# A change to a kernel

A Trainium2 kernel in raw Bass. Each change is traced through the code before it is run; then its result is given, and at the end why.

## The inputs

From the reference program:

~~~python
D_MODEL = 1024
BATCH = 1
SEQ = 1024
DEPTH = 2
CHUNK = 64
N_EVEN = (DEPTH + 1) // 2
N_ODD = DEPTH // 2
RMS_EPS = 1e-6
L2_EPS = 1e-6
F32 = jnp.float32
BRANCH_WIDTH = D_MODEL // 2
MIX_WIDTH = 2 * BRANCH_WIDTH
GDN_HEAD_DIM = 128
GDN_HEADS = BRANCH_WIDTH // GDN_HEAD_DIM
GDN_CONV = 4
SWA_HEAD_DIM = 64
SWA_Q_HEADS = BRANCH_WIDTH // SWA_HEAD_DIM
SWA_KV_HEADS = SWA_Q_HEADS // 4
SWA_KV_WIDTH = SWA_KV_HEADS * SWA_HEAD_DIM
SWA_WINDOW = 128
SWA_WINDOW_CHUNKS = SWA_WINDOW // CHUNK
REL_BUCKETS = 32
REL_MAX_DIST = SWA_WINDOW
S5_GROUP = 16
S5_GROUPS = BRANCH_WIDTH // S5_GROUP
S5_STATE = 64
RWKV_HEAD_DIM = 64
RWKV_HEADS = BRANCH_WIDTH // RWKV_HEAD_DIM
RWKV_DECAY_LORA = 64
RWKV_A_LORA = 64
RWKV_GN_EPS = 64e-5
RWKV_SHIFT_WIDTH = 3 * BRANCH_WIDTH + RWKV_DECAY_LORA + RWKV_A_LORA
EVEN_SIZES = (3 * BRANCH_WIDTH, GDN_HEADS, GDN_HEADS, BRANCH_WIDTH, BRANCH_WIDTH, SWA_KV_WIDTH, SWA_KV_WIDTH, BRANCH_WIDTH)
EVEN_COLS = sum(EVEN_SIZES)
~~~

The reference program's inputs, by name, type and shape:

~~~text
x: float32 [1, 1024, 1024]
even_norm: float32 [1, 1024]
even_w_in: float32 [1, 1024, 3336]
gdn_conv_w: float32 [1, 4, 1536]
gdn_a_log: float32 [1, 4]
gdn_dt_bias: float32 [1, 4]
gdn_out_norm: float32 [1, 128]
swa_q_norm: float32 [1, 64]
swa_k_norm: float32 [1, 64]
swa_sinks: float32 [1, 8]
even_w_out: float32 [1, 1024, 1024]
rel_bias: float32 [32, 8]
odd_norm: float32 [1, 1024]
odd_w_in: float32 [1, 1024, 3200]
s5_lambda_re: float32 [1, 32, 64]
s5_lambda_im: float32 [1, 32, 64]
s5_log_step: float32 [1, 32]
s5_b_re: float32 [1, 32, 64, 16]
s5_b_im: float32 [1, 32, 64, 16]
s5_c_re: float32 [1, 32, 16, 64]
s5_c_im: float32 [1, 32, 16, 64]
s5_d: float32 [1, 512]
s5_w_glu: float32 [1, 512, 1024]
rwkv_mu: float32 [1, 1664]
rwkv_w0: float32 [1, 512]
rwkv_w2: float32 [1, 64, 512]
rwkv_a0: float32 [1, 512]
rwkv_a2: float32 [1, 64, 512]
rwkv_k_k: float32 [1, 512]
rwkv_k_a: float32 [1, 512]
rwkv_r_k: float32 [1, 8, 64]
rwkv_ln_w: float32 [1, 512]
rwkv_ln_b: float32 [1, 512]
odd_w_out: float32 [1, 1024, 1024]
~~~

## The kernel

This version passes the check below. Parts that the changes do not touch are left out, as marked.

~~~python
from contextlib import ExitStack
import math
import numpy as np
import concourse.bass as bass
from concourse import mybir
F32 = mybir.dt.float32
F32R = mybir.dt.float32r
I32 = mybir.dt.int32
ALU = mybir.AluOpType
ACT = mybir.ActivationFunctionType
AX = mybir.AxisListType.X
D, T, P = 1024, 1024, 128
KT = D // P
NT = T // P
W = D // 2
WB = W // P
HG = 4
# ... lines 18 to 24 left out
C_ID, C_ONE, C_ONE2 = 0, 128, 256
# ... lines 26 to 28 left out
C_SUM = C_START + 1024
C_SUM2 = C_SUM + 63
# ... lines 31 to 37 stand in the diff
    c[:, C_ID:C_ID + P] = j == i
    c[:, C_ONE:C_ONE + P] = 1
# ... lines 40 to 54 left out
    for at, n, scale, eps in ((0, 8, 1, 64 * RMS_EPS), (8, 2, 1 / 64, RMS_EPS), (10, 4, 128, 128 * L2_EPS), (14, 4, 1, L2_EPS)):
        for q in range(4):
            c[32 * q + at:32 * q + at + n, C_PARAM], c[32 * q + at:32 * q + at + n, C_PARAM + 1] = scale, eps
    c[:, C_PARAM + 2], c[:, C_PARAM + 3] = 1 / 128, RMS_EPS
# ... lines 59 to 64 stand in the diff
        self.nc, self.ctx = nc, ctx
        self.taken = []
# ... lines 67 to 71 left out
        self.ps = ctx.enter_context(nc.psum_tensor("banks", [P, 8, 512], F32))
    def sem(self, name, kept=False):
        handle = self.nc.alloc_semaphore(name=name)
        if not kept:
            self.taken.append(handle)
        return handle
# ... lines 78 to 89 left out
    def rounded(self, name, col, shape):
        t = self.nc.alloc_sbuf_tensor_at(name, [P, int(np.prod(shape))], F32R, offset=self.base + 4 * col)
        v = t[:, :]
        if len(shape) == 2:
            v = v.rearrange("p (a b) -> p a b", b=shape[1])
        return v
    def at(self, col, shape, rows=(0, P)):
        n = int(np.prod(shape))
        (lo, area), = [(lo, area) for lo, hi, area in self.areas if lo <= col and col + n <= hi]
        v = area[rows[0]:rows[1], col - lo:col - lo + n]
        if len(shape) == 1:
            return v
        names = "abcd"[:len(shape)]
        return v.rearrange(f"p ({' '.join(names)}) -> p {' '.join(names)}", **{x: s for x, s in zip(names[1:], shape[1:])})
A_CST = 0
A_TABLE = 2400
A_EARLY = 2592
A_MISC = 3200
A_BIG = 4224
A_F = [20608 + 4096 * i for i in range(7)]
A_T = 49280
# ... lines 111 to 115 left out
        self.eng, self.sem, self.n = eng, sem, 0
# ... lines 117 to 120 left out
def bc(ap, n):
    p, a = ap.shape
    return ap.rearrange("p (a o) -> p a o", o=1).to_broadcast([p, a, n])
def three_passes(nc, out, w, x, start, stop):
    nc.tensor.matmul(out, w[0], x[1], start=start, stop=False)
    nc.tensor.matmul(out, w[1], x[0], start=False, stop=False)
    return nc.tensor.matmul(out, w[0], x[0], start=False, stop=stop)
def norm_transpose(co, tag, src, gain, ahead, first=None, kept=None, stored=()):
    nc = co.nc
    xh, xl = co.xt
# ... lines 131 to 139 left out
    ident = co.at(A_CST + C_ID, (P,))
    loaded = [co.sem(f"{tag}_loaded{i}") for i in range(deep)]
    gained, summed, squared, rooted, inverted, scaled, turned, gained_x, high, low_even, low_odd, one_hot = (
# ... lines 143 to 145 left out
    with nc.Block() as block:
# ... lines 147 to 164 left out
        def _(act):
# ... lines 166 to 177 left out
            for i in range(NT):
                if i >= rated:
                    if i + 1 < NT:
                        square(i + 1)
                    act.wait_ge(squared, i + 1 - rated)
                    nc.scalar.activation(sd[:, i:i + 1], ss[:, i:i + 1], ACT.Sqrt).then_inc(rooted, 1)
# ... lines 184 to 186 left out
            high_part(2 * NT - 2)
            high_part(2 * NT - 1)
# ... lines 189 to 194 stand in the diff
                dve.wait_ge(turned, n + 1)
                if n >= 4:
                    dve.wait_ge((low_even, low_odd)[n % 2], n // 2 - 1)
                nc.vector.tensor_tensor(tmp[n % 4], co.ps[:, n % 8, :].rearrange("p (k t) -> p k t", t=P),
                                        bc(gn[:, 4 * (n % 2):4 * (n % 2) + 4], P), ALU.mult).then_inc(gained_x, 1)
            def low_part(n):
                dve.wait_ge(high, n + 1)
                nc.vector.tensor_tensor(part(xl, n), tmp[n % 4], part(xh, n).bitcast(F32), ALU.subtract).then_inc(low_odd, 1)
            dve.wait_ge(gained, 16)
            for i in range(NT):
                if i >= rated:
                    dve.wait_ge(summed, i + 1 - rated)
# ... lines 207 to 245 left out
def project_ahead(co, tag, w, blocks, small=None):
    co.weights_in = [co.sem(f"{tag}_w{i}") for i in range(3)]
    co.small_in = co.sem(f"{tag}_small_in")
# ... lines 249 to 298 left out
def project(co, tag, w, blocks, conv_w=None, small=None, mu=None, also=None, beside=None, glu=None):
    nc = co.nc
    xh, xl = co.xt
# ... lines 302 to 304 left out
    RAW = T + 4
    raw = [co.at(A_T + RAW * i, (RAW,)) for i in range(2)]
# ... lines 307 to 316 stand in the diff
    if glu is not None:
        gates_made = co.sem(f"{tag}_gates_made")
    if conv_w is not None:
        cw_half = co.sem(f"{tag}_cw_half")
    small_out = None
    if small is not None:
        small_high, small_low, small_done, small_taken, small_turned, small_out = (
            co.sem(f"{tag}_{x}") for x in ("small_high", "small_low", "small_done", "small_taken", "small_turned", "small_out"))
    NB = len(blocks)
    slot_no, conv_no, post_no, spill_no, evac_no, glu_no = {}, {}, {}, {}, {}, {}
    for n, (_, kind, _) in enumerate(blocks):
# ... lines 328 to 339 left out
    co.u_spilled, co.finished, co.small_out = spilled, finished, small_out
    co.convolved = convolved
    tmp_of = lambda n: tmp[0 if n in glu_no else post_no.get(n, 0) % 2]
    with nc.Block() as block:
# ... lines 344 to 365 left out
        def _(pe):
            aside = Beside(beside, "tensor", pe)
            if small is not None:
# ... lines 369 to 382 stand in the diff
                    pe.wait_ge(evacuated, evac_no[n - 2] + 1)
                if n in glu_no:
# ... lines 385 to 414 left out
        def _(pool):
            aside = Beside(beside, "gpsimd", pool)
            for r in raw:
# ... lines 418 to 424 stand in the diff
                nc.gpsimd.tensor_tensor(wl[n % 2], wr[n % NW], wh[n % 2].bitcast(F32), ALU.subtract).then_inc(low, 1)
                aside.upto(n)
            aside.upto(NB)
        @block.scalar
        def _(act):
            def high_part(n):
                act.wait_ge(loaded[n % NW], weights[n])
                if n >= 2:
                    act.wait_ge(multiplied, n - 1)
                nc.scalar.activation(wh[n % 2], wr[n % NW], ACT.Copy).then_inc(high, 1)
# ... lines 435 to 440 left out
            def free_slot(n):
                before = by_slot.get(slot_no.get(n, 0) - 2)
                if before in conv_no:
                    act.wait_ge(convolved, conv_no[before] + 1)
                elif before in spill_no:
# ... lines 446 to 459 stand in the diff
                    act.wait_ge(small_turned, 1)
                    nc.scalar.activation(small[2], co.ps[:, 6, 0:NT * 8].rearrange("p (t n) -> p t n", t=NT), ACT.Copy).then_inc(small_out, 1)
# ... lines 462 to 503 left out
        def _(dve):
# ... lines 505 to 514 left out
            for n, (col, kind, dst) in enumerate(blocks):
# ... lines 516 to 529 left out
                if n in post_no:
# ... lines 531 to 540 left out
                                                       ALU.mult, ALU.mult).then_inc(finished, 1)
                    else:
# ... lines 543 to 549 stand in the diff
    sq = [co.at(A_T + 1024 * i, (T,)) for i in range(3)]
    rows = co.at(A_T + 2048, (Q,))
    high, low = co.row_parts
    scale, eps = (co.at(A_CST + C_PARAM + 2 * params + i, (1,)) for i in range(2))
    first_row = np.cumsum([0] + [P // item[1] for item in items]).tolist()
    hot, pairs = co.hot_r, co.pairs_r
    own_quarter = co.at(A_CST + C_QUARTER, (4,))
    quarters = [(slice(R * q, R * q + R), slice(Q * q, Q * q + Q)) for q in range(4)]
# ... lines 558 to 564 stand in the diff
        if fetch or ahead:
            @block.sync
            def _(sp):
                for dst, src, sem in ahead:
                    sp.dma_start(dst, src).then_inc(sem, 16)
                if late is not None:
                    sp.dma_start(*late).then_inc(late_in, 16)
                for dst, src in fetch:
                    sp.dma_start(dst, src).then_inc(fetched, 16)
                if fetch:
                    sp.wait_ge(fetched, 16 * len(fetch))
# ... lines 576 to 595 left out
        def _(pe):
# ... lines 597 to 603 left out
            pe.wait_ge(low_r, 4)
            for n, item in enumerate(items):
                if n >= 3:
                    pe.wait_ge(normed, n - 2)
                r = first_row[n]
                for h in range(2):
                    out = co.ps[:, 2 + 2 * (n % 3) + h, :]
                    spreader = pairs[:, r // 2, :] if item[1] == 64 else hot[:, r:r + 1].to_broadcast([P, P])
                    nc.tensor.matmul(out, spreader, low[:, hs[h]], start=True, stop=False)
                    last = nc.tensor.matmul(out, spreader, high[:, hs[h]], start=False, stop=True)
                last.then_inc(spread, 1)
# ... lines 615 to 620 stand in the diff
            for q, (_, of) in enumerate(quarters):
                dve.wait_ge(high_r, q + 1)
                nc.vector.scalar_tensor_tensor(low[:, of], rows, own_quarter[:, q:q + 1], high[:, of].bitcast(F32), ALU.mult, ALU.subtract).then_inc(low_r, 1)
            for n, (x, group, gain, gate) in enumerate(items):
                dve.wait_ge(spread, n + 1)
# ... lines 626 to 628 left out
                nc.vector.scalar_tensor_tensor(v, v, gain, co.ps[:, 2 + 2 * (n % 3):4 + 2 * (n % 3), :], ALU.mult, ALU.mult).then_inc(normed, 1)
# ... lines 630 to 632 left out
def diagonal_blocks(nc, dst, store, first, b):
    rows = slice(32 * b, 32 * b + 32)
    return nc.scalar.activation(dst[rows, first:first + 4, :], store[rows, first:first + 4, 32 * b:32 * b + 32], ACT.Copy)
def invert(co, tag, store, at, first_bank=0, four=False, pace=lambda t: t, paces={}, ready=None, free=None):
# ... lines 637 to 645 left out
    bank = lambda rows, i, s: co.ps[rows, i, :].rearrange("p (m s) -> p m s", s=s)
# ... lines 647 to 665 left out
        link = Chain(dve, chain)
# ... lines 667 to 801 left out
def gdn_invert(co):
# ... lines 803 to 806 left out
    own = program["scalar"]
    def scalar(act):
        yield from own(act)
        yield 23.5
# ... lines 811 to 816 stand in the diff
def gdn_front(co, a_log, dt_bias):
    nc = co.nc
    k = co.at(A_F[1], (HG, T))
    N, Q, ROW = NT * HG, T // 4, 14
    ba = co.at(A_MISC + 192, (NT, 2 * HG))
    beta, g, gc, egc, ktl, egl, nbe = (co.at(at, (N,)) for at in gdn_views())
    dtb, alog = co.at(A_MISC + 480, (HG,)), co.at(A_MISC + 484, (HG,))
# ... lines 824 to 829 stand in the diff
    rows = co.at(A_F[3] + 3072, (Q,))
    high, low = (co.rounded(f"k_rows_{n}", A_F[3] + 1024 * i, (T,)) for i, n in enumerate(("hi", "lo")))
    scale, eps = (co.at(A_CST + C_PARAM + i, (1,)) for i in range(2))
    own_quarter = co.at(A_CST + C_QUARTER, (4,))
    quarters = [(slice(32 * q, 32 * q + 32), slice(Q * q, Q * q + Q)) for q in range(4)]
    n_st = co.at(A_F[4], (N, P))
    blocks = co.at(GDN_INVERT["blocks"], (N, 32))
    decay, scored = ([co.at(A_F[3] + 1024 + 1024 * i + 512 * c, (HG, P)) for c in range(2)] for i in range(2))
# ... lines 838 to 846 stand in the diff
        sp.dma_start(dtb, dt_bias.rearrange("(o h) -> o h", o=1).to_broadcast([P, HG])).then_inc(loaded, 16)
        sp.dma_start(alog, a_log.rearrange("(o h) -> o h", o=1).to_broadcast([P, HG])).then_inc(loaded, 16)
    def scalar(act):
        def square(n):
            act.wait_ge(co.finished, n + 1)
            if n >= 3:
                act.wait_ge(summed, n - 2)
            nc.scalar.activation(sq[n % 3], k[:, n, :], ACT.Square).then_inc(squared, 1)
        def slices(c):
            act.wait_ge(n_made, c + 2)
            for b in range(4):
                own = slice(32 * b, 32 * b + 32)
# ... lines 859 to 880 left out
        for q, (_, of) in enumerate(quarters):
# ... lines 882 to 901 left out
    def tensor(pe):
        for n in range(HG):
            yield n + 2
            pe.wait_ge(squared, n + 1)
            for own, of in quarters:
                last = nc.tensor.matmul(co.ps[own, 4, 0:Q], co.at(A_CST + C_SUM + 31 - ROW - n, (32,)), sq[n % 3][:, of], start=n == 0, stop=n == HG - 1)
            last.then_inc(summed, 1)
        yield 7
# ... lines 910 to 920 stand in the diff
                out, hs = co.ps[:, 4 + 2 * (n % 2) + h, :], slice(512 * h, 512 * h + 512)
                spreader = co.hot_r[:, ROW + n:ROW + n + 1].to_broadcast([P, P])
                nc.tensor.matmul(out, spreader, low[:, hs], start=True, stop=False)
                last = nc.tensor.matmul(out, spreader, high[:, hs], start=False, stop=True)
            last.then_inc(spread, 1)
        for c in range(NT):
            yield 10 + 0.5 * c
            ct = slice(c * P, (c + 1) * P)
            if c == 0:
                pe.wait_ge(normed, HG)
# ... lines 931 to 941 stand in the diff
    def vector(dve):
        link = Chain(dve, dch)
        yield 2
        dve.wait_ge(loaded, 32)
        dve.wait_ge(co.small_out, 1)
        link(nc.vector.tensor_tensor(v3(soft[:, 0, :]), ba[:, :, HG:2 * HG], per_head(dtb), ALU.add))
        nc.vector.tensor_scalar(v3(soft[:, 1, :]), ba[:, :, 0:HG], -1.0, None, ALU.mult).then_inc(on_dve, 1)
        yield 4
        dve.wait_ge(on_act, 4)
        link(nc.vector.tensor_scalar(beta, beta, 0.5, 0.5, ALU.mult, ALU.add))
        nc.vector.tensor_scalar(part, part, 1.0, None, ALU.add).then_inc(on_dve, 1)
        yield 6
        dve.wait_ge(rooted, 1)
        nc.vector.reciprocal(rows, rows).then_inc(inverted, 1)
        dve.wait_ge(on_act, 5)
        link(nc.vector.scalar_tensor_tensor(soft, soft, 0.0, part, ALU.max, ALU.add))
        link(nc.vector.tensor_scalar(log_beta, soft[:, 1, :], -1.0, None, ALU.mult))
        nc.vector.scalar_tensor_tensor(v3(g), v3(soft[:, 0, :]), -1.0, per_head(alog), ALU.mult, ALU.mult).then_inc(on_dve, 1)
        yield 7
        dve.wait_ge(on_pe, 2)
# ... lines 962 to 967 stand in the diff
        for n in range(HG):
            yield 8 + n // 2
            dve.wait_ge(spread, n + 1)
            v = k[:, n, :].rearrange("p (h t) -> p h t", h=2)
            nc.vector.tensor_tensor(v, v, co.ps[:, 4 + 2 * (n % 2):6 + 2 * (n % 2), :], ALU.mult).then_inc(normed, 1)
        yield 9.5
        dve.wait_ge(on_act, 6)
        link(nc.vector.scalar_tensor_tensor(nbe, beta, -1.0, egc, ALU.mult, ALU.mult))
        for c in range(NT):
            yield 10 + c // 2
            dve.wait_ge(decayed, c + 1)
            dve.wait_ge(products, c + 1)
            link(nc.vector.tensor_tensor(scored[c % 2], bank(6 + c % 2), decay[c % 2], ALU.mult))
            nc.vector.tensor_tensor(n_st[:, c * HG:(c + 1) * HG, :], scored[c % 2], strict, ALU.mult).then_inc(n_made, 1)
    return dict(sync=sync, scalar=scalar, tensor=tensor, vector=vector)
# ... lines 983 to 994 stand in the diff
    first_half = lambda pair: co.ps[:, pair, 0:256].rearrange("p (h t) -> p h t", h=2)
    second_half = lambda pair: co.ps[:, pair, 256:512].rearrange("p (h t) -> p h t", h=2)
    cumulated, turned_k, turned_v, products, clipped, decayed, grown, masked, q_scaled, k_out, v_out, qkd = (
        co.sem(f"gdn_{x}") for x in ("cumulated", "turned_k", "turned_v", "products", "clipped", "decayed", "grown", "masked", "q_scaled", "k_out", "v_out", "qkd"))
# ... lines 999 to 1001 left out
    def gpsimd(pool):
        yield -9
        nc.gpsimd.memset(S, 0.0).then_inc(zeroed, 1)
# ... lines 1005 to 1013 left out
    def tensor(pe):
        for c in range(-1, NT):
            ct, nt = slice(c * P, (c + 1) * P), slice((c + 1) * P, (c + 2) * P)
            if c >= 0:
# ... lines 1018 to 1028 left out
                for n, pair, heads in pairs(c):
                    pe.wait_ge(resid, 2 * (n + 1))
                    for j, h in enumerate(heads):
                        last = nc.tensor.matmul(second_half(pair)[:, j, :], n_st[:, c * HG + h, :], R[:, h, :], start=True, stop=True)
                    last.then_inc(vn_made, 1)
            if c + 1 < NT:
# ... lines 1035 to 1044 stand in the diff
                    last = nc.tensor.transpose(bank(3)[:, h, :], k[:, h, nt], ident)
                last.then_inc(turned_k, 1)
# ... lines 1047 to 1128 left out
def bias_beside(co, rel_bias, early):
# ... lines 1130 to 1133 left out
    co.skew = nc.dram_tensor("bias_by_query", (heads, 64 * 192), F32, kind="Internal").ap()
    tabled, hotted, tabulated, skewed = (co.sem(f"bias_{x}") for x in ("tabled", "hotted", "tabulated", "skewed"))
    def sync(sp):
# ... lines 1137 to 1145 left out
        sp.dma_start(co.skew.rearrange("a (q x) -> a q x", x=192),
                     table.rearrange("a (o x) -> a o x", o=1).to_broadcast([heads, 64, 192])).then_inc(skewed, 16)
# ... lines 1148 to 1151 left out
    def tensor(pe):
        yield 3
        pe.wait_ge(tabled, 16)
        nc.tensor.matmul(co.ps[0:heads, 7, 0:192], rb, co.at(A_CST + C_HOT, (192,), (0, 32)), start=True, stop=True).then_inc(hotted, 1)
    def vector(dve):
        yield 4
        dve.wait_ge(hotted, 1)
# ... lines 1159 to 1168 stand in the diff
    kd, vw, bias, bias0 = swa_views(co)
    kb, vbp = co.at(A_BIG + 1088, (T,)), co.at(A_BIG, (T + 64,))
    qb = co.at(A_F[3], (WB, T))
    sink, no_sink = co.at(A_MISC + 564, (WB,)), co.at(A_MISC + 696, (WB,))
# ... lines 1173 to 1179 stand in the diff
    sunk = co.sem("swp_sunk")
    scored, added, maxed, inverted, powered, normed, turned, pt_out, mixed, gated, dch = (
        co.sem(f"swa_{x}") for x in ("scored", "added", "maxed", "inverted", "powered", "normed", "turned", "pt_out", "mixed", "gated", "dch"))
# ... lines 1183 to 1185 left out
    def sync(sp):
        yield -9
        for h in range(2):
            sp.dma_start(kd[64 * h:64 * h + 64, 1 - h, 64:], kb[64 - 64 * h:128 - 64 * h, :]).then_inc(moved, 16)
# ... lines 1190 to 1195 left out
        for to, src, sem in ahead:
# ... lines 1197 to 1205 left out
    def tensor(pe):
# ... lines 1207 to 1211 left out
        for n in range(-1, steps + 1):
# ... lines 1213 to 1225 left out
            if n + 1 < steps:
# ... lines 1227 to 1236 left out
                for c in range(C):
                    for b in range(WB):
                        m = C * (n + 1) + c
                        for h in range(2):
                            own = slice(64 * h, 64 * h + 64)
# ... lines 1242 to 1253 left out
        link = Chain(dve, dch)
# ... lines 1255 to 1318 left out
def delta_norm(co, x, gain, gate):
    nc = co.nc
    Q, N = T // 4, WB
# ... lines 1322 to 1324 left out
    rows = co.at(here, (Q,))
# ... lines 1326 to 1328 left out
    squared, summed, rooted, inverted, high_r, low_r, spread, gated = (
        co.sem(f"eo_{n}") for n in ("squared", "summed", "rooted", "inverted", "high_r", "low_r", "spread", "gated"))
    co.delta_normed = normed = co.sem("eo_normed")
# ... lines 1332 to 1340 left out
        for q, (_, of) in enumerate(quarters):
# ... lines 1342 to 1370 left out
        for q, (_, of) in enumerate(quarters):
# ... lines 1372 to 1381 left out
def project_out(co, tag, w, mixed, hi_at, lo_at, res, dst, stored, paces, ready, w_at, first_row=0, fetched=False, fetch=(), keep=None):
# ... lines 1383 to 1389 left out
    loaded = fetched or [co.sem(f"{tag}_w{i}") for i in range(3)]
# ... lines 1391 to 1398 left out
    summed, squared, rooted, rated = (co.sem(f"{tag}_{x}") for x in ("summed", "squared", "rooted", "rated"))
# ... lines 1400 to 1447 left out
    def tensor(pe):
        def products(t, k):
# ... lines 1450 to 1470 left out
    def vector(dve):
# ... lines 1472 to 1476 left out
        for t in range(NT):
# ... lines 1478 to 1480 left out
            if keep and t < NT - 1:
                dve.wait_ge(summed, t + 1)
                nc.vector.tensor_scalar(ss[:, t:t + 1], ss[:, t:t + 1], 1.0 / D, RMS_EPS, ALU.mult, ALU.add).then_inc(squared, 1)
                dve.wait_ge(rooted, t + 1)
                nc.vector.reciprocal(rs[:, t:t + 1], sd[:, t:t + 1]).then_inc(rated, 1)
    return dict(sync=sync, scalar=scalar, gpsimd=gpsimd, tensor=tensor, vector=vector)
def start(co):
    nc = co.nc
# ... lines 1489 to 1495 stand in the diff
    co.hot_r = co.rounded("one_hot", A_MISC + 832, (32,))
    co.pairs_r = co.rounded("pairs", A_T + 3072, (5, P))
    co.eps_at = {RMS_EPS: A_MISC + 568, GN_EPS: A_MISC + 569, 128 * L2_EPS: A_MISC + 570, 64 * RMS_EPS: A_MISC + 571}
# ... lines 1499 to 1503 left out
def even_layer(co, a, cst, x, dst):
    nc = co.nc
    q, k, v, qb = ([co.at(A_F[i] + T * b, (T,)) for b in range(WB)] for i in range(4))
    za, zb = ([co.at(A_F[i] + T * b, (T,)) for b in range(WB)] for i in (5, 6))
    kb, vb = co.at(A_BIG + 1088, (T,)), co.at(A_BIG + 64, (T,))
# ... lines 1509 to 1514 left out
    kvb = nc.dram_tensor("even_keys", (2, P, T), F32, kind="Internal").ap()
# ... lines 1516 to 1518 left out
    qn, kn, on = (co.at(A_MISC + 560 + i, (1,)) for i in range(3))
    col = lambda ap: ap.rearrange("(p o) -> p o", o=1)
    gains_in = co.sem("gains_in")
    gains = [(qn[0:64], col(a["swa_q_norm"][0]), gains_in), (qn[64:128], col(a["swa_q_norm"][0]), gains_in),
             (kn[0:64], col(a["swa_k_norm"][0]), gains_in), (kn[64:128], col(a["swa_k_norm"][0]), gains_in),
             (on, col(a["gdn_out_norm"][0]), gains_in)]
# ... lines 1525 to 1531 stand in the diff
    side_by_side(co, swa_attend(co, a["swa_sinks"][0], co.at(A_F[6], (WB, T)), w_ahead), gdn_state(co))
    kept = [co.at(A_F[4 if t < 4 else 3] + 1024 * (t % 4), (D,)) for t in range(NT)]
    out_stored = [co.sem(f"eout_stored{i}", kept=True) for i in range(3)]
    side_by_side(co, clearing(co, at=100), delta_norm(co, v, on, za),
                 project_out(co, "eout", a["even_w_out"][0], zb + v, [A_F[0] + 1024 * k for k in range(KT)], [A_F[6] + 1024 * k for k in range(WB)] + [A_F[2] + 1024 * k for k in range(WB)],
                             x, dst, out_stored, NORM_PACES, (co.delta_normed, 2 * WB), A_F[3], first_row=W, fetched=w_in, keep=kept))
# ... lines 1538 to 1564 left out
        self.before = [[whole[:, 0:2, :], whole[:, 2:4, :]], half]
# ... lines 1566 to 1584 left out
    co.s5_loaded, co.b_in, co.d_in = (co.sem(f"s5_{x}", kept=True) for x in ("loaded", "b_in", "d_in"))
# ... lines 1586 to 1599 left out
    co.c_in = co.sem("s5_c_in")
    return [(co.s5.cnat[i][:, :, d, :], a[f"s5_c_{name}"][0].rearrange("g c p -> (g c) p").rearrange("(n q) p -> q n p", q=P), co.c_in)
            for i, name in enumerate(("re", "im")) for d in range(2)]
def s5_beside(co, a, u5, y5, ahead):
# ... lines 1604 to 1608 left out
    ident = co.at(A_CST + C_ID, (P,))
    co.r7_loads = 16 * len(ahead)
    (step_out, rates, grown, angles, turned_angles, c_turned, c_taken, bp_made, ck_made, bp_turned, bp_taken, zeroed, k_made, k_out, placed,
     fed, scanned, made, y_out, cubed, tanhed, gelu, high, low, dch, ahead_in) = (co.sem(f"s5_{x}") for x in (
         "step_out", "rates", "grown", "angles", "turned_angles", "c_turned", "c_taken", "bp_made", "ck_made", "bp_turned", "bp_taken",
         "zeroed", "k_made", "k_out", "placed", "fed", "scanned", "made", "y_out", "cubed", "tanhed", "gelu", "high", "low", "dch", "ahead_in"))
    gelu_in, u_in, y_stored = ([co.sem(f"s5_{x}{b}") for b in range(WB)] for x in ("gelu_in", "u_in", "y_stored"))
    co.r7_loaded = ahead_in
# ... lines 1617 to 1718 left out
    def tensor(pe):
# ... lines 1720 to 1732 left out
        def kernels(b):
# ... lines 1734 to 1740 left out
            for m in range(4):
                for g in range(2):
                    at, rows = 4 * b + m, slice(64 * g, 64 * g + 64)
# ... lines 1744 to 1756 left out
        def outputs(b):
# ... lines 1758 to 1766 left out
            for g in range(2):
                rows = slice(64 * g, 64 * g + 64)
# ... lines 1769 to 1800 left out
    def vector(dve):
        yield -1
        link = Chain(dve, dch)
# ... lines 1804 to 1845 left out
        complex_product(nc, link, s.bp, [deep(x, 8) for x in s.pwr], [wide(x, 8) for x in s.bb], s.bp_parts)
# ... lines 1847 to 1853 left out
        complex_product(nc, link, s.ck, [deep(x, 9) for x in s.pw], [wide(x, 9) for x in s.cc], s.ck_parts)
# ... lines 1855 to 1863 left out
        for at, powers in ((4, (1, 2, 4)), (5, (8, 16)), (6, (32,)), (7, (64,))):
# ... lines 1865 to 1869 left out
            for m in powers:
                pairs = NPAIR // 2 if m == 64 else NPAIR
                tm = [co.at(A_F[0] + 2304 + 512 * i, (pairs, m)) for i in range(2)]
                for lo in range(0, NPAIR, pairs):
                    own = slice(lo, lo + pairs)
# ... lines 1875 to 1877 left out
        def scan(b):
            mine = slice(4 * b, 4 * b + 4)
            flat = lambda x: x.rearrange("p a c -> p (a c)")
            er, ei, hr, hi = flat(s.rot[0][:, mine, :]), flat(s.rot[1][:, mine, :]), flat(s.h[0]), flat(s.h[1])
# ... lines 1882 to 1897 left out
            for i, (x, t_, op) in enumerate(((hr, t1_, ALU.subtract), (hi, t0, ALU.add))):
                for n in range(2):
                    own = slice(2 * n, 2 * n + 2)
# ... lines 1901 to 1956 left out
        self.lw, self.g, self.centred, self.late = ([co.at(at + 1024 * j, (T,)) for j in range(2)] for at in (
            (A_BIG + 4096, A_BIG + 6144, A_F[0], A_F[0] + 2048) if half else (A_BIG + 2048, A_BIG + 4096, A_BIG + 6144, A_BIG + 12288)))
# ... lines 1959 to 1973 left out
def clearing(co, at=-2, done=None):
# ... lines 1975 to 1992 left out
def r7_prepare(co, x, paces):
# ... lines 1994 to 1997 left out
     e0_out, e2_out, e1_out, formed, bonus, bout, b_rated, used, zeroed, pairs_made, kept, sliced, dch) = (co.sem(f"r7p{half}_{y}") for y in (
         "started", "halved", "made", "v_placed", "tanhed", "rated", "mixed", "kk_raw", "squared", "summed", "rooted", "inverted", "high_r", "low_r", "spread", "normed",
         "paired", "centred", "shifted", "e0_out", "e2_out", "e1_out", "formed", "bonus", "bout", "b_rated", "used", "zeroed", "pairs_made",
         "kept", "sliced", "dch"))
# ... lines 2002 to 2007 left out
    rows = co.at(A_T + 3336, (Q,))
# ... lines 2009 to 2014 left out
    def tensor(pe):
        at = paces["tensor"]
        for i, (j, part) in enumerate(((0, 0), (0, 1), (1, 0), (1, 1))):
# ... lines 2018 to 2024 left out
            cols, rows_ = slice((x.b0 + j) * P, (x.b0 + j + 1) * P), slice(64 * part, 64 * part + 64)
# ... lines 2026 to 2059 left out
        for c in range(NT):
# ... lines 2061 to 2070 left out
            for h in range(4):
                j, rows_ = h // 2, slice(64 * (h % 2), 64 * (h % 2) + 64)
                last = nc.tensor.matmul(banks(c)[:, h % 2, j * P:(j + 1) * P], x.b[rows_, j, c * P:(c + 1) * P], x.kk[rows_, j, c * P:(c + 1) * P], start=True, stop=True)
            last.then_inc(pairs_made, 1)
    def scalar(act):
        at = paces["scalar"]
# ... lines 2077 to 2113 left out
        for c0, c1 in ((0, 3), (3, 6), (6, 8)):
            yield at["slices"](c1)
            act.wait_ge(kept, c1)
            for b in range(4):
                own = slice(32 * b, 32 * b + 32)
                nc.scalar.activation(x.blocks[own, 4 * c0:4 * c1, :], x.n_st[own, 4 * c0:4 * c1, 32 * b:32 * b + 32], ACT.Copy).then_inc(sliced, 1)
    def gpsimd(pool):
        at = paces["gpsimd"]
# ... lines 2122 to 2141 left out
    def vector(dve):
        link = Chain(dve, dch)
        tt, ts = nc.vector.tensor_tensor, nc.vector.tensor_scalar
        at = paces["vector"]
# ... lines 2146 to 2176 left out
        def decayed(j):
# ... lines 2178 to 2191 left out
        for q, (_, of) in enumerate(quarters):
# ... lines 2193 to 2219 left out
def r7_state(co, x):
# ... lines 2221 to 2223 left out
    ident = co.at(A_CST + C_ID, (P,))
    tok = [[co.at(A_T + 384 * (2 * j + i), (3, P)) for i in range(2)] for j in range(2)]
    S, R, SA = (co.at(A_T + 1536 + 256 * i, (2, P)) for i in range(3))
# ... lines 2227 to 2373 left out
    co.gates_in = gates_in
    return dict(sync=sync)
def r7_finish(co, x, gated, at, first_bank, pace):
# ... lines 2377 to 2382 left out
    ident = co.at(A_CST + C_ID, (P,))
    summed, rooted, normed, turned, mapped, done, dch = (co.sem(f"r7n{half}_{y_}") for y_ in ("summed", "rooted", "normed", "turned", "mapped", "done", "dch"))
    c_ = lambda n, j: x.cols[n][:, x.b0 + j:x.b0 + j + 1]
    co.finish_done = done
    def vector(dve):
        link = Chain(dve, dch)
# ... lines 2389 to 2412 left out
        nc.scalar.activation(rs, var, ACT.Sqrt, bias=co.at(co.eps_at[GN_EPS], (1,)), scale=1.0 / 64).then_inc(rooted, 1)
# ... lines 2414 to 2434 left out
    at = lambda name, b: ODD[name] + P * b
# ... lines 2436 to 2450 left out
    side_by_side(co, clearing(co, at=4), invert(co, "ri0", first.n_st, R7_INVERT[0]), r7_prepare(co, second, beside_preparation(33)))
    side_by_side(co, clearing(co, at=4), r7_state(co, first), invert(co, "ri1", second.n_st, R7_INVERT[1], pace=lambda t: 1.5 * t))
    side_by_side(co, clearing(co, at=4), gates_of(co, zg), r7_state(co, second), r7_finish(co, first, (co.gates_in, 64), A_BIG, 0, lambda t: 5 + 3.4 * t))
    side_by_side(co, clearing(co, at=100), r7_finish(co, second, None, A_BIG + 4096, 6, lambda t: t),
                 project_out(co, "oout", a["odd_w_out"][0], zc + r, [A_F[2] + 1024 * k for k in range(KT)], [A_F[0] + 1024 * k for k in range(KT)], x, dst,
                             co.output_stored, FINISH_PACES, (co.finish_done, 2), A_F[4], fetch=[(zc[b], oc[b]) for b in range(WB)]))
# ... lines 2457 to 2462 left out
        co = Core(nc, ctx)
# ... lines 2464 to 2479 left out
~~~

## The check

Each version is built for the chip and then run in the instruction-level simulator with its race detector on. The run must end, and the outputs must be finite and agree with the reference within bounds. A version can fail by a data race, a semaphore race, a deadlock, NaN or inf, wrong values, a read of memory that it has not written, or a refusal by the build. The simulator fills memory that was never written with NaN and refuses most reads of bytes that still belong to an earlier tile.

## Change 1, to the kernel above

~~~diff
--- before.py
+++ after.py
@@ -31,7 +31,10 @@
 C_PARAM = C_SUM2 + 63
 C_ROW = C_PARAM + 6
 C_QUARTER = C_ROW + 32
-C_ALL = C_QUARTER + 4
+C_FOLD = C_QUARTER + 4
+C_CHUNK = C_FOLD + 8
+C_HEAD = C_CHUNK + 8
+C_ALL = C_HEAD + 4
 def constants():
     c = np.zeros((P, C_ALL), np.float32)
     j, i = np.arange(P)[:, None], np.arange(P)[None, :]
@@ -59,6 +62,9 @@
     c[:, C_PARAM + 4], c[:, C_PARAM + 5] = 1, L2_EPS
     c[:, C_ROW:C_ROW + 32] = j % 32 == np.arange(32)
     c[:, C_QUARTER:C_QUARTER + 4] = j // 32 == np.arange(4)
+    c[:, C_FOLD:C_FOLD + 8] = (j < 16) & (j % 8 == np.arange(8))
+    c[:, C_CHUNK:C_CHUNK + 8] = j % 32 // HG == np.arange(8)
+    c[:, C_HEAD:C_HEAD + HG] = j % HG == np.arange(HG)
     return c
 class Core:
     def __init__(self, nc, ctx):
@@ -189,6 +195,7 @@
             if first is not None:
                 act.wait_ge(co.constants_in, 16)
                 nc.scalar.activation(co.hot_r, co.at(A_CST + C_ROW, (32,)), ACT.Copy).then_inc(one_hot, 1)
+                nc.scalar.activation(co.chunk_r, co.at(A_CST + C_CHUNK, (NT,)), ACT.Copy).then_inc(one_hot, 1)
         @block.vector
         def _(dve):
             def gained_part(n):
@@ -307,10 +314,11 @@
     tmp = [co.at(A_F[5] + 7168, (T,)), co.at(A_T + 2 * RAW, (T,))]
     cw = co.at(A_MISC + 64, (12, 4))
     mus = co.at(A_MISC + 64, (13,))
-    wsmall = co.at(A_MISC + 128, (KT * 8,))
-    sh, sl = co.small_parts
+    wsmall = co.at(A_MISC + 128, (KT, 8))
+    sw = co.small_parts
+    sh, sl = sw[:, :, 0:8], sw[:, :, 8:16]
     loaded, small_in = co.weights_in, co.small_in
-    narrow = co.at(A_F[4] + 3072, (T,), (0, 8))
+    narrow = co.at(A_F[4] + 3072, (T,), (0, 16))
     spilled, gate_in = ([co.sem(f"{tag}_{x}{i}") for i in range(2)] for x in ("spilled", "gate_in"))
     cw_in, high, low, multiplied, evacuated, convolved, tanhed, finished, pads, dch = (
         co.sem(f"{tag}_{x}") for x in ("cw_in", "high", "low", "multiplied", "evacuated", "convolved", "tanhed", "finished", "pads", "dch"))
@@ -369,14 +377,14 @@
                 pe.wait_ge(small_low, 1)
                 for h in range(2):
                     for k in range(KT):
-                        last = three_passes(nc, co.ps[0:8, 4 + h, :], (sh[:, k, :], sl[:, k, :]), [x[:, k, h * 512:(h + 1) * 512] for x in (xh, xl)],
-                                            k == 0, k == KT - 1)
+                        for x in (xl, xh):
+                            last = nc.tensor.matmul(co.ps[0:16, 4 + h, :], sw[:, k, :], x[:, k, h * 512:(h + 1) * 512], start=k == 0 and x is xl, stop=k == KT - 1 and x is xh)
                 last.then_inc(small_done, 1)
             for n in range(NB):
                 if n == 1 and small is not None:
                     pe.wait_ge(small_taken, 1)
                     for t in range(NT):
-                        last = nc.tensor.transpose(co.ps[:, 6, t * 8:(t + 1) * 8], narrow[:, t * P:(t + 1) * P], co.at(A_CST + C_ID, (8,), (0, 8)))
+                        last = nc.tensor.matmul(co.ps[:, 6, t * 8:(t + 1) * 8], narrow[:, t * P:(t + 1) * P], co.at(A_CST + C_FOLD, (8,), (0, 16)), start=True, stop=True)
                     last.then_inc(small_turned, 1)
                 pe.wait_ge(low, n + 1)
                 if n >= 2 and n - 2 in evac_no:
@@ -418,7 +426,7 @@
                 nc.gpsimd.memset(r[:, 0:4], 0.0).then_inc(pads, 1)
             if small is not None:
                 pool.wait_ge(small_high, 1)
-                nc.gpsimd.tensor_tensor(sl.rearrange("p k n -> p (k n)"), wsmall, sh.rearrange("p k n -> p (k n)").bitcast(F32), ALU.subtract).then_inc(small_low, 1)
+                nc.gpsimd.tensor_tensor(sl, wsmall, sh.bitcast(F32), ALU.subtract).then_inc(small_low, 1)
             for n in range(NB):
                 aside.upto(n - 0.5)
                 pool.wait_ge(high, n + 1)
@@ -446,14 +454,14 @@
                     act.wait_ge(spilled[slot_no[before] % 2], spills[before])
             if small is not None:
                 act.wait_ge(small_in, 16)
-                nc.scalar.activation(sh.rearrange("p k n -> p (k n)"), wsmall, ACT.Copy).then_inc(small_high, 1)
+                nc.scalar.activation(sh, wsmall, ACT.Copy).then_inc(small_high, 1)
             high_part(0)
             high_part(1)
             aside = Beside(beside, "scalar", act)
             aside.upto(-1)
             if small is not None:
                 act.wait_ge(small_done, 1)
-                nc.scalar.activation(narrow.rearrange("p (h t) -> p h t", h=2), co.ps[0:8, 4:6, :], ACT.Copy).then_inc(small_taken, 1)
+                nc.scalar.activation(narrow.rearrange("p (h t) -> p h t", h=2), co.ps[0:16, 4:6, :], ACT.Copy).then_inc(small_taken, 1)
             for n, (col, kind, dst) in enumerate(blocks):
                 aside.upto(n - 0.5)
                 if n == 2 and small is not None:
@@ -543,7 +551,7 @@
                         nc.vector.scalar_tensor_tensor(y, t_, 1.0, y, ALU.add, ALU.mult).then_inc(finished, 1)
                 aside.upto(n)
             aside.upto(NB)
-def norm_blocks(co, tag, items, params, fetch=(), ahead=(), late=None):
+def norm_blocks(co, tag, items, params, fetch=(), ahead=(), late=None, expand=None):
     nc = co.nc
     old = co.old_sems() if late is not None else []
     R, Q = 32, T // 4
@@ -558,7 +566,7 @@
     N = len(items)
     paired, squared, summed, rooted, inverted, high_r, low_r, spread, normed, gated, fetched = (co.sem(f"{tag}_{x}") for x in (
         "paired", "squared", "summed", "rooted", "inverted", "high_r", "low_r", "spread", "normed", "gated", "fetched"))
-    late_in = co.sem(f"{tag}_late")
+    late_in, expanded = co.sem(f"{tag}_late"), co.sem(f"{tag}_expanded")
     hs = [slice(512 * h, 512 * h + 512) for h in range(2)]
     gates = [n for n, item in enumerate(items) if item[3] is not None]
     with nc.Block() as block:
@@ -615,6 +623,8 @@
         @block.vector
         def _(dve):
             nc.vector.tensor_copy(pairs.rearrange("p i (m c) -> p (i m) c", c=64), bc(co.at(A_CST + C_ROW, (10,)), 64)).then_inc(paired, 1)
+            if expand is not None:
+                by_head_of(co, *expand).then_inc(expanded, 1)
             dve.wait_ge(rooted, 1)
             nc.vector.reciprocal(rows, rows).then_inc(inverted, 1)
             dve.wait_ge(inverted, 1)
@@ -811,6 +821,11 @@
         finished(act)
     program["scalar"] = scalar
     return program
+def by_head_of(co, out, rows):
+    nc = co.nc
+    own = slice(0, 2 * NT * HG)
+    return nc.vector.tensor_tensor(out[own, :, :], rows[own, :].bitcast(F32).rearrange("p (o t) -> p o t", o=1).to_broadcast([2 * NT * HG, HG, P]),
+                                   bc(co.at(A_CST + C_HEAD, (HG,), (0, 2 * NT * HG)), P), ALU.mult)
 def gdn_views():
     m = A_MISC
     return [m + 256 + 32 * i for i in range(7)]
@@ -824,6 +839,10 @@
     t1 = co.at(A_MISC + 488, (N,))
     soft, part = co.at(A_F[3] + 3432, (2, N)), co.at(A_F[3] + 3496, (2, N))
     log_beta = co.at(A_F[3] + 3592, (N,))
+    comb_rows = co.rounded("comb_rows", A_F[3] + 3624, (P,))
+    by_head = co.rounded("comb_by_head", A_F[3] + 3072, (HG, P))
+    both_parts, low_half = slice(0, 2 * N), slice(N, 2 * N)
+    all_rows = co.ps[both_parts, 7, 0:2 * P].rearrange("p (i t) -> p i t", i=2)
     v3 = lambda x: x.rearrange("p (t h) -> p t h", h=HG)
     per_head = lambda x: x.rearrange("p (o h) -> p o h", o=1).to_broadcast([P, NT, HG])
     sq = [co.at(A_F[3] + 1024 * i, (T,)) for i in range(3)]
@@ -838,9 +857,9 @@
     strict = co.at(A_CST + C_UT0 + P, (P,)).rearrange("p (o t) -> p o t", o=1).to_broadcast([P, HG, P])
     ident, upper = co.at(A_CST + C_ID, (P,)), co.at(A_CST + C_UT0, (P,))
     bank = lambda b: co.ps[:, b, :].rearrange("p (h t) -> p h t", h=HG)
-    loaded, on_act, on_dve, on_pe, squared, summed, rooted, inverted, high_r, low_r, spread, normed, cumulated, products, decayed, n_made, clipped, sliced, dch = (
+    loaded, on_act, on_dve, on_pe, squared, summed, rooted, inverted, high_r, low_r, spread, normed, cumulated, products, decayed, n_made, clipped, sliced, rowed, headed, dch = (
         co.sem(f"gdf_{x}") for x in ("loaded", "on_act", "on_dve", "on_pe", "squared", "summed", "rooted", "inverted", "high_r", "low_r", "spread", "normed",
-                                     "cumulated", "products", "decayed", "n_made", "clipped", "sliced", "dch"))
+                                     "cumulated", "products", "decayed", "n_made", "clipped", "sliced", "rowed", "headed", "dch"))
     co.n_sliced, co.n_made = sliced, n_made
     def sync(sp):
         yield 0
@@ -910,11 +929,18 @@
         pe.wait_ge(on_dve, 3)
         nc.tensor.matmul(co.ps[:, 5, 0:N], upper, g, start=True, stop=True).then_inc(on_pe, 1)
         nc.tensor.matmul(co.ps[:, 6, 0:N], co.at(A_CST + C_ONE, (P,)), g, start=True, stop=True).then_inc(on_pe, 1)
+        for part_ in range(2):
+            own = slice(N * part_, N * part_ + N)
+            nc.tensor.matmul(co.ps[own, 7, 0:P], g, upper, start=True, stop=False)
+            nc.tensor.matmul(co.ps[own, 7, 0:P], log_beta, ident, start=False, stop=True)
+            last = nc.tensor.matmul(co.ps[own, 7, P:2 * P], g, upper, start=True, stop=True)
+        last.then_inc(rowed, 1)
         for n in range(HG):
             yield 8 + n // 2
             if n == 0:
                 pe.wait_ge(low_r, 4)
                 pe.wait_ge(on_dve, 4)
+                pe.wait_ge(headed, 1)
             if n >= 2:
                 pe.wait_ge(normed, n - 1)
             for h in range(2):
@@ -931,11 +957,7 @@
             if c >= 2:
                 pe.wait_ge(decayed, c - 1)
                 pe.wait_ge(n_made, c - 1)
-            for h in range(HG):
-                s = c * HG + h
-                nc.tensor.matmul(bank(4 + c % 2)[:, h, :], g[:, s:s + 1].to_broadcast([P, P]), upper, start=True, stop=False)
-                last = nc.tensor.matmul(bank(4 + c % 2)[:, h, :], log_beta[:, s:s + 1].to_broadcast([P, P]), ident, start=False, stop=True)
-            last.then_inc(cumulated, 1)
+            nc.tensor.matmul(bank(4 + c % 2), co.chunk_r[both_parts, c:c + 1].to_broadcast([2 * N, P]), by_head[both_parts, :, :], start=True, stop=True).then_inc(cumulated, 1)
             for h in range(HG):
                 last = nc.tensor.matmul(bank(6 + c % 2)[:, h, :], k[:, h, ct], k[:, h, ct], start=True, stop=True)
             last.then_inc(products, 1)
@@ -962,6 +984,11 @@
         link(nc.vector.tensor_copy(gc, co.ps[:, 5, 0:N]))
         link(nc.vector.tensor_copy(egl, co.ps[:, 6, 0:N]))
         nc.vector.tensor_tensor(t1, egl, gc, ALU.subtract).then_inc(on_dve, 1)
+        dve.wait_ge(rowed, 1)
+        for i, rows_ in enumerate((comb_rows, co.gc_rows)):
+            link(nc.vector.tensor_copy(rows_[both_parts, :], all_rows[:, i, :]))
+            link(nc.vector.tensor_tensor(rows_[low_half, :], co.ps[low_half, 7, P * i:P * i + P], rows_[low_half, :].bitcast(F32), ALU.subtract))
+        by_head_of(co, by_head, comb_rows).then_inc(headed, 1)
         for q, (_, of) in enumerate(quarters):
             dve.wait_ge(high_r, q + 1)
             nc.vector.scalar_tensor_tensor(low[:, of], rows, own_quarter[:, q:q + 1], high[:, of].bitcast(F32), ALU.mult, ALU.subtract).then_inc(low_r, 1)
@@ -983,12 +1010,13 @@
 def gdn_state(co):
     nc = co.nc
     q, k, v = (co.at(A_F[i], (HG, T)) for i in range(3))
-    beta, g, gc, egc, ktl, egl, nbe = (co.at(at, (NT * HG,)) for at in gdn_views())
+    beta, _, gc, _, ktl, egl, nbe = (co.at(at, (NT * HG,)) for at in gdn_views())
+    rows_in = slice(0, 2 * NT * HG)
     n_st = co.at(A_F[4], (NT * HG, P))
     G = A_BIG + 2112
     qk_at, kt_at, bv_at = ([co.at(G + 1536 * i + 512 * j, (HG, P)) for i in range(2)] for j in range(3))
     decay, grow = ([co.at(G + 3072 + 1024 * j + 512 * i, (HG, P)) for i in range(2)] for j in range(2))
-    VN, R, S = co.at(G + 5120, (HG, P)), co.at(A_BIG + 15488, (HG, P)), co.at(A_T + 3072, (HG, P))
+    VN, R, S = co.at(G + 5120, (HG, P)), co.at(A_BIG + 15552, (HG, P)), co.at(A_T + 3072, (HG, P))
     ident, upper = co.at(A_CST + C_ID, (P,)), co.at(A_CST + C_UT0, (P,))
     incl = upper.rearrange("p (o t) -> p o t", o=1).to_broadcast([P, HG, P])
     bank = lambda b: co.ps[:, b, :].rearrange("p (h t) -> p h t", h=HG)
@@ -1035,10 +1063,7 @@
                 yield 10 * c + 4
                 if c >= 0:
                     pe.wait_ge(v_out, c + 1)
-                for h in range(HG):
-                    s = (c + 1) * HG + h
-                    last = nc.tensor.matmul(bank(2)[:, h, :], g[:, s:s + 1].to_broadcast([P, P]), upper, start=True, stop=True)
-                last.then_inc(cumulated, 1)
+                nc.tensor.matmul(bank(2), co.chunk_r[rows_in, c + 1:c + 2].to_broadcast([2 * NT * HG, P]), co.gc_by_head[rows_in, :, :], start=True, stop=True).then_inc(cumulated, 1)
                 if c >= 0:
                     pe.wait_ge(qkd, c + 1)
                 for h in range(HG):
@@ -1159,10 +1184,10 @@
         nc.vector.tensor_copy(table, co.ps[0:heads, 7, 0:192]).then_inc(tabulated, 1)
     return dict(sync=sync, tensor=tensor, vector=vector)
 def swa_views(co):
-    kd = co.at(A_BIG + 8192, (2, T + 64))
-    vw = co.at(A_BIG + 8192 + 2176, (16, P))
-    bias = co.at(A_BIG + 8192 + 2176 + 2048, (WB, P))
-    bias0 = co.at(A_BIG + 8192 + 2176 + 2048 + 512, (WB, P))
+    kd = co.at(A_BIG + 8256, (2, T + 64))
+    vw = co.at(A_BIG + 8256 + 2176, (16, P))
+    bias = co.at(A_BIG + 8256 + 2176 + 2048, (WB, P))
+    bias0 = co.at(A_BIG + 8256 + 2176 + 2048 + 512, (WB, P))
     return kd, vw, bias, bias0
 def swa_attend(co, sinks, zb, ahead):
     nc = co.nc
@@ -1173,7 +1198,7 @@
     ident = co.at(A_CST + C_ID, (P,))
     C, NC = 2, T // 64
     sc = [co.at(A_T + 1024 * i, (C * WB, P)) for i in range(3)]
-    pt = [co.at(A_BIG + 13440 + 1024 * i, (C * WB, P)) for i in range(2)]
+    pt = [co.at(A_BIG + 13504 + 1024 * i, (C * WB, P)) for i in range(2)]
     mx, es, sm, nm = ([co.at(A_MISC + 600 + 32 * i + 8 * j, (C * WB,)) for i in range(3)] for j in range(4))
     steps = NC // C
     moved, padded, vw_turned, vout, doubled, biased, biases = (co.sem(f"swp_{x}") for x in ("moved", "padded", "turned", "vout", "doubled", "biased", "biases"))
@@ -1489,7 +1514,10 @@
     co.constants_in, co.identity_in, set_ = co.sem("constants"), co.sem("identity"), co.sem("epsilons")
     co.xt = [co.rounded(f"xt_{n}", A_BIG + 8192 * i, (KT, T)) for i, n in enumerate(("hi", "lo"))]
     co.w_parts = [[co.rounded(f"w_{n}{i}", A_F[5] + 3072 + 2048 * m + 1024 * i, (KT, P)) for i in range(2)] for m, n in enumerate(("hi", "lo"))]
-    co.small_parts = [co.rounded(f"wsmall_{n}", A_MISC + 704 + 64 * i, (KT, 8)) for i, n in enumerate(("hi", "lo"))]
+    co.small_parts = co.rounded("wsmall_parts", A_EARLY, (KT, 16))
+    co.chunk_r = co.rounded("one_chunk", A_MISC + 992, (NT,))
+    co.gc_rows = co.rounded("gc_rows", A_MISC + 864, (P,))
+    co.gc_by_head = co.rounded("gc_by_head", A_BIG + 7744, (HG, P))
     co.row_parts = [co.rounded(f"rows_{n}", A_T + 1024 * i, (T,)) for i, n in enumerate(("hi", "lo"))]
     co.row_parts_big = [co.rounded(f"rows_big_{n}", A_BIG + 1024 * i, (T,)) for i, n in enumerate(("hi", "lo"))]
     co.two_pairs_r = co.rounded("two_pairs", A_T + 3632, (2, P))
@@ -1525,7 +1553,7 @@
     norm_transpose(co, "en", x, a["even_norm"][0], project_ahead(co, "ep", a["even_w_in"][0], blocks, small) + gains, first=cst)
     project(co, "ep", a["even_w_in"][0], blocks, conv_w=a["gdn_conv_w"][0], small=small, also=(gains_in, 16 * len(gains)),
             beside=together(bias_beside(co, a["rel_bias"], s5_early(co, a)), gdn_front(co, a["gdn_a_log"][0], a["gdn_dt_bias"][0]), gdn_invert(co)))
-    norm_blocks(co, "eq", [(x_, 64, qn, None) for x_ in qb] + [(kb, 64, kn, None)] + [(x_, 128, 1.0, None) for x_ in q], 0, late=(kb, kvb[0]),
+    norm_blocks(co, "eq", [(x_, 64, qn, None) for x_ in qb] + [(kb, 64, kn, None)] + [(x_, 128, 1.0, None) for x_ in q], 0, late=(kb, kvb[0]), expand=(co.gc_by_head, co.gc_rows),
                 fetch=[(vb, kvb[1])] + [(zb[b], zg[WB + b]) for b in range(WB)] + [(za[b], zg[b]) for b in range(WB)])
     w_in = [co.sem(f"eout_w{k}", kept=True) for k in range(3)]
     w_ahead = [(co.at(A_F[3] + 1024 * k, (D,)), a["even_w_out"][0][W + k * P:W + (k + 1) * P, :], sem) for k, sem in enumerate(w_in)]
~~~

### Trace

**Step 1. The hunks, in order.**
- Constants: C_FOLD (8), C_CHUNK (8) and C_HEAD (4) are added, so C_ALL grows by 20 columns.
- `norm_transpose`: ACT also writes `co.chunk_r`, a second increment of `one_hot`.
- `project`: `sw` is (KT, 16), `sh` and `sl` are views of it, and `narrow` has 16 rows. Banks 4 and 5 take 16 rows. Bank 6 is filled by C_FOLD matmuls in place of transposes.
- `norm_blocks`: `expand` runs `by_head_of` on DVE, with semaphore `expanded`.
- `gdn_front`: new `comb_rows`, `by_head`, PE rows in bank 7, and semaphores `rowed` and `headed`. One matmul replaces eight for `cumulated`.
- `gdn_state`: one matmul from `co.gc_by_head`. R, `kd`, `vw`, the biases and `pt` move by 64 columns.
- `start`: `small_parts` moves to A_EARLY; `chunk_r`, `gc_rows` and `gc_by_head` are placed.

**Step 2. Does the constant block still fit below A_TABLE = 2400?** C_START is in lines left out, so the total cannot be formed. The growth is 20 columns. The values are right: C_FOLD selects rows j and j+8 for j < 8, C_CHUNK gives (j % 32) // 4, and C_HEAD gives j % 4.

**Step 3. Is the small projection still the same sum?** `sw[:, k, :]` holds high in columns 0 to 7 and low in 8 to 15. The loop runs xl with start at k = 0, then xh, and ends with stop at k = 7 on xh. Rows 0 to 7 hold high products and rows 8 to 15 hold low products, the low-low term included. The fold matmul has K = 16, from 16 rows of `narrow` and 16 rows of the constant, and adds row j to row j+8. Eight outputs of 8 columns lie side by side in bank 6, each with start and stop; a later start clears bits and not data, as the Trainium skill's PSUM page states. This part is numerically sound.

**Step 4. Who else uses A_EARLY while `sw` is live?** `sw` covers columns 2592 to 2719. ACT and Pool write it, and PE reads it until `small_done`. `s5_early(co, a)` and the early loads of `bias_beside` are in lines left out, so whether a DMA lands there in that interval cannot be settled.

**Step 5. The moved spans.** `VN` ends at A_BIG + 2112 + 5120 + 512 = A_BIG + 7744, where `gc_by_head` begins; it ends at 8256, where `kd` begins. 8256 + 2176 + 2048 + 1024 = 13504 starts `pt`, whose two slots end at 15552. R then ends at 16064, below 16384, the size of the area up to A_F[0] = 20608. In A_MISC, `hot_r` covers 832 to 863, `gc_rows` 864 to 991 and `chunk_r` 992 to 999. No two of these meet.

**Step 6. Is `chunk_r` ready?** It is written in the `norm_transpose` block and read in the next block. No wait on `one_hot` is printed. `hot_r` is read across the same block end, and nothing printed decides it further.

**Step 7. Bank 7 in `gdn_front`.** PE waits `on_dve` 3. For rows 0 to 31 and then 32 to 63 it writes g times upper plus log_beta times ident in columns 0 to 127, then g times upper in 128 to 255 with its own start. The first pair is closed before the second start clears the bits, so the data stays. DVE waits `rowed` 1 before it reads. Later, `products` for c = 1 writes bank 7, but PE waited `normed` HG at c = 0, and those increments follow `headed` on DVE. The bank has no conflict here.

**Step 8. The high and low rows.** `tensor_copy` rounds all 64 rows. The linked `tensor_tensor` on rows 32 to 63 takes one PSUM input and one SBUF input, which is legal, and leaves the remainder. With `chunk_r` equal to 1 at p % 32 // 4 == c, and by_head nonzero at head p % 4, K = 64 gives all four heads of chunk c in 512 columns, exactly one bank. The arithmetic is right.

**Step 9. Which bytes does `by_head` occupy?** `by_head = co.rounded("comb_by_head", A_F[3] + 3072, (HG, P))` covers A_F[3] + 3072 to + 3583, on partitions 0 to 63 when written. In the same function, `rows = co.at(A_F[3] + 3072, (Q,))` covers + 3072 to + 3327. `soft` (+ 3432) and `part` (+ 3496) are also inside, but DVE uses them last before `on_dve` 3. `log_beta` at + 3592 and `comb_rows` at + 3624 are outside. Is `rows` dead when `by_head` is written?

**Step 10. The order on DVE.** At yield 6 `nc.vector.reciprocal(rows, rows).then_inc(inverted, 1)` makes the inverse norms. At yield 7 DVE runs the two row loops, then `by_head_of(co, by_head, comb_rows).then_inc(headed, 1)`. Only after that comes, for q = 0, `dve.wait_ge(high_r, 1)` and `scalar_tensor_tensor(low[:, of], rows, own_quarter..., high..., mult, subtract)`. So `rows` is still live; it is read four more times, for q = 0 to 3, after being overwritten on partitions 0 to 63.

**Step 11. Is the write ordered against those reads?** DVE waits `high_r` and never `headed`; only PE waits `headed`. No wait on the completion of `by_head_of` lies between it and the read of `rows` by the next DVE instruction. The Trainium skill's VectorE page says that the DRAIN does not make a same-engine read-after-write safe, and that AWS's compiler treats one as needing a semaphore. The rest of this code uses `link` or `dve.wait_ge(inverted, 1)` for that purpose. This pair is unordered on every schedule. ACT's high parts are in lines left out, yet DVE waits `high_r` only after the write, so ACT's use of `rows` would be unprotected as well, unless an earlier `on_act` covers it.

**Step 12. What would the values be if the write landed first?** Row 14 (head 0 of k, quarter 0) has p % 4 = 2, so `by_head` columns 0 to 255 there are zero. Then low = 0 - high, and high plus low spreads 0. k for the first 256 tokens of head 0 becomes zero, which is a wrong result.

**Step 13. The rest.** In `norm_blocks`, `by_head_of` reads `gc_rows` written in the previous block and writes `gc_by_head`, which overlaps neither `row_parts` nor `pairs`. The `gdn_state` matmul reads it a block later. These look sound from the printed lines.

**Step 14. Weighing.** The overlap of `by_head` with the live `rows` is certain from printed lines. It is an unordered write and read first, and wrong values second. With the race detector on, the data race should be reported before any output is compared. The possible A_EARLY conflict would fall in the same class. The forecast is a data race.

Verdict before the run: it fails with a data race (chance of passing: 3 in 100).

### Result

The version failed with a data race.

~~~text
RaceCondition: Single-core race (core 0)
WRITE(comb_by_head_430) without proper synchronization with prior op READ(features_51) which is Activation instruction #78, but this WRITE is only synchronized with Activation instructions through #74.
Prior Instruction I-2367 : ACT Activation out=[dt.float32r@k_rows_hi_431_set+768:[[1024, 128], [1, 256]]] in=[dt.float32@features_51_set+15360:[[28672, 128], [1, 256]], 0, dt.float32@constants_49_set+2279:[[4224, 128], [1, 1]], 0] func=ActivationFunctionType.Copy  update:S[gdf_high_r]++1
Current Instruction I-2759 : DVE TensorTensor wait:S[gdf_dch]>=10 out=[dt.float32r@comb_by_head_430_set:[[512, 64], [1, 512]]] in=[dt.float32@comb_rows_429_set:[[128, 64], [0, 4], [1, 128]], dt.float32@constants_49_set+2296:[[4224, 64], [1, 4], [0, 128]]] op=AluOpType.mult  update:S[gdf_headed]++1
~~~

## Trying a fix

Steps 9 to 11 found this fault: `comb_by_head_430`, written by I-2759 after `gdf_dch` 10, overlaps `rows`. I-2367, ACT #78, reads `rows` for quarter 3 (`k_rows_hi` +768), but the write is ordered only through #74. It must follow all `high_r` and `low_r` increments.

~~~diff
--- before.py
+++ after.py
@@ -989,8 +989,9 @@
             link(nc.vector.tensor_copy(rows_[both_parts, :], all_rows[:, i, :]))
             link(nc.vector.tensor_tensor(rows_[low_half, :], co.ps[low_half, 7, P * i:P * i + P], rows_[low_half, :].bitcast(F32), ALU.subtract))
-        by_head_of(co, by_head, comb_rows).then_inc(headed, 1)
         for q, (_, of) in enumerate(quarters):
             dve.wait_ge(high_r, q + 1)
             nc.vector.scalar_tensor_tensor(low[:, of], rows, own_quarter[:, q:q + 1], high[:, of].bitcast(F32), ALU.mult, ALU.subtract).then_inc(low_r, 1)
+        dve.wait_ge(low_r, 4)
+        by_head_of(co, by_head, comb_rows).then_inc(headed, 1)
         for n in range(HG):
             yield 8 + n // 2
~~~

The wait on `high_r` 4 covers ACT's four reads of `rows`, and `low_r` 4 covers DVE's four, so the overlay is written only over dead bytes. PE already waits for `low_r` 4 and `headed` 1, and neither ACT's high parts nor the low parts need `headed`, so no cycle appears. The open risk is a hidden conflict in left-out lines, chiefly early loads near `A_EARLY`. Chance of passing: 82 in 100.

The patched version passed the check.

The run confirms that the order closes the reported race and, in the simulator, that no other fault shows; the patched version was not run on a chip. The patch cures the fault and keeps the whole change. It gives up `by_head_of` running before the low parts; PE's n = 0 spread, which waits for `headed`, now waits behind that later write. That ACT's high parts do not need `headed` was a guess at left-out lines.

## Why change 1 failed

The rule, from the message and the code, is that the first write to reused bytes must be ordered after every use of their old contents. Before the change no printed line of `gdn_front` wrote the columns of `rows` after the reciprocal, so its late readers needed no guard against a write of this function.

On a chip. The overwrite covers partitions 0 to 63, the rows of quarters 0 and 1. The read for q = 0 follows it with no wait on its completion and may see old or new bytes. The read for q = 1 comes one DVE instruction later, so `low` is built from wrong values there whatever ACT's timing (not run).

The trace in hindsight. Steps 9 to 11 decided it. Step 11 put the DVE pair first; the checker named the ACT pair, which that step also gave, conditionally, because ACT's lines are left out. The message closes that condition.

Step 7 is incomplete: the next writer of bank 7 is the n = 1 spread (4 + 2 * 1 + 1 = 7), and the wait on `headed` orders it after DVE's reads in both the failing and the patched version, so its conclusion stands.

The message also settles step 2: `C_QUARTER` is 2276 and `C_HEAD` 2296, so the block ends at 2300, below 2400. The patched version settles, for the simulator, the doubt of step 4, which rested on left-out lines, and that of step 6. It does not have the wrong values of step 12 (not run in the failing version).

To carry over. When a new buffer is laid over bytes of an older one in SBUF, list every read and write of the old contents on each engine, the writer's own queue included, and check that the first write of the new buffer is ordered after all of them, by a wait, a chain of waits or an explicit drain.
